# A change to a kernel

A Trainium2 kernel in raw Bass. Each change is traced through the code before it is run; then its result is given, and at the end why.

## The inputs

From the reference program:

~~~python
D_MODEL = 1024
BATCH = 1
SEQ = 512
DEPTH = 1
GRID_W = 64
CTX_LEN = 256
N_Q_HEADS = 8
N_KV_HEADS = 2
HEAD_DIM = 64
GROUP = N_Q_HEADS // N_KV_HEADS
ATTN_DIM = N_Q_HEADS * HEAD_DIM
KV_DIM = N_KV_HEADS * HEAD_DIM
CONV_DIM = D_MODEL - ATTN_DIM
MIX_DIM = ATTN_DIM + CONV_DIM
CONV_K = 3
OFF_K = ATTN_DIM
OFF_V = OFF_K + KV_DIM
OFF_B = OFF_V + KV_DIM
OFF_C = OFF_B + CONV_DIM
OFF_U = OFF_C + CONV_DIM
MIX_IN_DIM = OFF_U + CONV_DIM
D_FF = 2816
N_MOD = 9
ROPE_THETA = 10000.0
Q_BLOCK = 128
ATTN_SCALE = HEAD_DIM ** -0.5
EPS = 1e-6
D_MIX = D_MODEL
RET_HEADS = 4
RET_WIDTH = D_MIX // 2
RET_DK = RET_WIDTH // RET_HEADS
RET_DV = RET_WIDTH // RET_HEADS
GLA_HEADS = 4
GLA_WIDTH = D_MIX - RET_WIDTH
GLA_DV = GLA_WIDTH // GLA_HEADS
GLA_DK = GLA_DV // 2
GLA_RANK = 16
GLA_GATE_NORM = 16.0
CHUNK = 64
ROPE_BASE = 10000.0
N_KEYS = 128
N_EXPERTS = N_KEYS * N_KEYS
PEER_HEADS = 8
PEER_TOPK = 16
PEER_DQ = 256
PEER_BLOCK = 128
N_MOD_2 = 6
IN_COLS = sum(IN_SIZES)
def setup_inputs(seed=0):
    out = dict(first_inputs(seed))
    for name, value in second_inputs(seed + 1).items():
        if name != "x":
            out[name + "_2"] = value
    return out
def setup_inputs(seed=0):
    import zlib
    import numpy as np
    out = dict(_drawn_inputs(seed))
    spreads = {}
    factors = {'norm_ffn1': 4.836,
     'q_norm': 8.0,
     'k_norm': 8.0,
     'attn_out_norm': 3.888,
     'conv_out_norm': 3.896,
     'norm_ffn2': 5.283,
     'norm1_w_2': 5.11,
     'norm2_w_2': 4.561,
     'gla_gk_bias_f_2': 7.121,
     'gla_gk_bias_b_2': 7.716,
     'norm_f_w_2': 2.837}
    for name, (base, spread) in spreads.items():
        noise = np.random.default_rng([zlib.crc32(name.encode()), seed]).standard_normal(out[name].shape)
        drawn = base * np.exp(spread * noise) if base else spread * noise
        out[name] = __import__('jax').numpy.asarray(drawn.astype(out[name].dtype))
    for name, factor in factors.items():
        out[name] = (out[name] * factor).astype(out[name].dtype)
    return out
~~~

## The kernel

This version passes the check below. Parts that the changes do not touch are left out, as marked.

~~~python
from contextlib import ExitStack
import concourse.bass as bass
import numpy as np
from concourse import mybir
F32 = mybir.dt.float32
F32R = mybir.dt.float32r
U32 = mybir.dt.uint32
I32 = mybir.dt.int32
ALU = mybir.AluOpType
ACT = mybir.ActivationFunctionType
AX_X = mybir.AxisListType.X
ds = bass.ds
P = 128
D = 1024
# ... lines 15 to 17 left out
TC = T + C
# ... lines 19 to 23 left out
TILE = KD * P
SLOT = 4096
# ... lines 26 to 28 left out
MOD_COLS = 4 * P
# ... lines 30 to 37 left out
GLA_SCALE = 64 ** -0.5
CHUNK = 64
NCH = T // CHUNK
# ... lines 41 to 47 stand in the diff
for _name, _n in (("tokens", 6), ("ffn1_in", 44), ("ffn1_out", 16), ("q", 4), ("k", 1), ("v", 1), ("gb", 4), ("vT", 1),
                  ("gc", 4), ("u", 4), ("rope_q", 4), ("rope_k", 1), ("kdup", 2), ("scores", 32),
                  ("mix_out", 8), ("ffn2_in", 22), ("ffn2_out", 8), ("tokens2", 2), ("rq", 4), ("rk", 4),
                  ("rv", 8), ("rg", 4), ("gq", 2), ("gk", 2), ("gv", 8), ("gg", 4), ("lr", 1),
                  ("rope_r", 8), ("decay", 4), ("ret", 24), ("gla0", 9), ("gla1", 9), ("w_out", 8),
                  ("peer_q", 16), ("keys", 2), ("peer_s", 8), ("xb", 4), ("xtok", 4), ("rows", 2)):
    UNIT[_name] = _at
# ... lines 55 to 72 left out
ROWS = {}
# ... lines 74 to 82 left out
CONST = {}
# ... lines 84 to 89 left out
N_CONST = _at
# ... lines 91 to 97 left out
def constants():
    t = np.zeros((P, N_CONST), np.float32)
    def put(name, value):
        at, n = CONST[name]
# ... lines 102 to 140 left out
def build(nc, a, out):
    with ExitStack() as ctx:
        def sb(name, cols, dt=F32, parts=P):
            return ctx.enter_context(nc.sbuf_tensor(name, [parts, cols], dt))
        def sb_split(name, cols):
            at = -(-nc.sbuf_base // 32) * 32
# ... lines 147 to 149 left out
        def sem(name):
            return ctx.enter_context(nc.semaphore(name))
        acc = pb("acc", [P, 4, 512])
# ... lines 153 to 155 left out
        cst = sb("cst", N_CONST)
        resid = sb("resid", KD * TC)
        hid, hid_parts = sb_split("hid", 2 * KD * TC)
        wring, wring_parts = sb_split("wring", 2 * SLOT)
        modw = sb("modw", 2 * TILE)
        arena, arena_parts = sb_split("arena", 17148)
# ... lines 162 to 166 left out
        squares = sb("squares", 2 * TC)
        rstd = sb("rstd", TC)
        tmp = sb("tmp", TC)
# ... lines 170 to 174 left out
        modrows = sb("modrows", MOD_COLS)
        def c_(name, parts=P):
            at, n = CONST[name]
            return cst[0:parts, at:at + n]
        def v_(name, j=0, n=1):
            at = ROWS[name][0] + j
            return vec[:, at:at + n]
        ident, ones = c_("ident"), c_("ones")
# ... lines 183 to 205 left out
        def hi(at, *shape):
            n = int(np.prod(shape))
            v = hid[:, at:at + n]
            if len(shape) == 2:
                return v.rearrange("p (a b) -> p a b", a=shape[0])
            if len(shape) == 3:
                return v.rearrange("p (a b c) -> p a b c", a=shape[0], b=shape[1])
            return v
# ... lines 214 to 224 left out
        cos_pairs, sin_pairs = hi(0, T), hi(T, T)
# ... lines 226 to 228 left out
        gq = modw[:, 0:2 * T].rearrange("p (a t) -> p a t", a=2)
        lr = modw[0:32, 2 * T:2 * T + TC]
        dist, cos_halves, sin_halves = hi(0, N_DIST), hi(1152, T), hi(1664, T)
        DX, DC = hi(3072, 2, N_DX), hi(4864, 2, N_DC)
        la = hi(6144, 2 * 2, TC).rearrange("p (d a) t -> p d a t", d=2)
        retP = hi(9216, 2, T)
        gG, gE, gkt, gS = ar(6144, 2, TC), ar(7680, 2, TC), ar(9216, 2, T), ar(10240, 2, NCH, P)
        gla_decay = dec[:, 48:64].rearrange("p (a c) -> p a c", a=2)
# ... lines 237 to 260 stand in the diff
        tok_loaded, tok2_loaded = sem("tok_loaded"), sem("tok2_loaded")
        const_loaded, vec_loaded = sem("const_loaded"), sem("vec_loaded")
        dist_loaded, keys_loaded = sem("dist_loaded"), sem("keys_loaded")
        w_loaded = [sem(f"w_loaded{i}") for i in range(W_RING)]
        w_high, w_ready = sem("w_high"), sem("w_ready")
        f_loaded = [sem(f"f_loaded{i}") for i in range(2)]
# ... lines 267 to 273 stand in the diff
        rows_zeroed, vec_turned, vec_ready, cond_ready = sem("rows_zeroed"), sem("vec_turned"), sem("vec_ready"), sem("cond_ready")
        sq_ready, sq_used, rstd_ready = sem("sq_ready"), sem("sq_used"), sem("rstd_ready")
        h_scaled, h_ready, x1_ready = sem("h_scaled"), sem("h_ready"), sem("x1_ready")
        silu_ready = sem("silu_ready")
        dve_step, act_step = sem("dve_step"), sem("act_step")
        normed = sem("normed")
        copied = sem("copied")
        negmax_ready, exp_ready, prob_ready = sem("negmax_ready"), sem("exp_ready"), sem("prob_ready")
        probT_ready, probT_act, probT_dve = sem("probT_ready"), sem("probT_act"), sem("probT_dve")
        o_ready, o_copied = sem("o_ready"), sem("o_copied")
        mods_ready, conv_ready = sem("mods_ready"), sem("conv_ready")
        pairs_loaded, halves_loaded = sem("pairs_loaded"), sem("halves_loaded")
        decay_abs, decay_exp, la_ready, ln_ready = sem("decay_abs"), sem("decay_exp"), sem("la_ready"), sem("ln_ready")
# ... lines 287 to 297 stand in the diff
        out_stored, inv_ready = sem("out_stored"), sem("inv_ready")
        block = ctx.enter_context(nc.Block())
        class Tally:
            def __init__(self):
                self.sq = self.job = self.step = 0
        def pairs(eng, steps, body, first=0):
            for s in range(first):
                body(s // 2, s % 2)
            if steps // 2 > first // 2:
                with eng.Fori(first // 2, steps // 2) as i:
# ... lines 308 to 311 left out
        def emptied(eng, u):
            eng.wait_ge(acc_free[u % 2], u // 2 + CREDIT)
        @block.tensor
        def _(pe):
# ... lines 316 to 381 left out
                nc.tensor.matmul(bank, c_("zero"), cst[:, 0:512], start=True, stop=True)
# ... lines 383 to 389 left out
            def ffn_in(name, width, halves, h_before, mods=False):
# ... lines 391 to 393 left out
                def step(i, blk):
                    for q in range(units):
                        sub, hf = q // halves, q % halves
                        u0 = base + q
# ... lines 398 to 421 left out
                def step(i, p):
                    pe.wait_ge(f_loaded[p], i * 32 + (uses * 128 + 32))
                    for hf in range(halves):
                        u0 = base + p * halves + hf
                        b = 2 * (u0 % 2)
                        pe.wait_ge(acc_free[u0 % 2], i * halves + (u0 // 2 + 1))
                        for f in range(FT):
                            mm = product(acc[:, b, 0:width], Wf[:, p, f, :],
                                         ff[:, f, hf * width:(hf + 1) * width], f, FT - 1)
                        mm.then_inc(acc_ready, 1)
                    if mods:
                        mod_later(p, i + OUT_HALVES // 2, 1, i * 32 + 16 * (2 * FT + p + 1), stage=2 if isinstance(i, int) else 0)
# ... lines 434 to 596 left out
            for d in range(2):
# ... lines 598 to 608 left out
                for pr in range(2):
                    for hh in range(2):
                        h, at = 2 * pr + hh, pr * P + hh * 64
# ... lines 612 to 615 left out
                for pr in range(2):
                    b = begin(base + 3 + pr)
                    for c in range(NCH):
                        rows = slice(64 * (c % 2), 64 * (c % 2) + 64)
                        for hh in range(2):
                            h, at = 2 * pr + hh, pr * P + hh * 64
# ... lines 622 to 625 left out
                def gla_out(h):
                    emptied(pe, base + 5 + h)
                    for r in range(4):
                        nc.tensor.matmul(banks[h][:, r * P:(r + 1) * P], gv[:, r, h * P:(h + 1) * P],
                                         gP[:, h % 2, r * P:(r + 1) * P], start=(d == 0 and r == 0), stop=False,
                                         skip_group_check=True)
# ... lines 632 to 673 left out
            for t in range(4):
# ... lines 675 to 679 left out
                mm.then_inc(acc_ready, 1)
            for t in range(4):
                b = begin(UNIT["xtok"] + t)
                for j in range(KD):
                    mm = nc.tensor.transpose(acc[:, b + j // 4, (j % 4) * P:(j % 4 + 1) * P], x_[:, j, t * P:(t + 1) * P], ident)
                mm.then_inc(acc_ready, 1)
            pe.wait_ge(rowsrc_ready, 16)
            for w in range(2):
                b = begin(UNIT["rows"] + w)
                for j in range(KD):
                    mm = nc.tensor.matmul(acc[:, b + j // 4, (j % 4) * P:(j % 4 + 1) * P], rowsrc[:, (w * KD + j), :],
                                          ident, start=True, stop=True)
# ... lines 692 to 714 stand in the diff
            def link(ins):
                n.step += 1
                ins.then_inc(act_step, 1)
                act.wait_ge(act_step, n.step)
            def run(o, i, func, **kw):
                return nc.scalar.activation(o, i, func, **kw)
            def unit(u):
                act.wait_ge(acc_ready, u + 1)
                return 2 * (u % 2)
            def wide(b, cols=1024):
                return acc[:, b:b + 2, :].rearrange("p a n -> p (a n)")[:, 0:cols]
# ... lines 726 to 764 left out
            def silus(name, width, halves, mods=False):
                base, s0, units = UNIT[name], TILE_OF[name], 2 * halves
                def step(i, w=None):
                    for q in range(units):
                        u0 = base + q
                        act.wait_ge(acc_ready, i * units + (u0 + 1))
                        run(sg[:, u0 % 2, 0:width], acc[:, 2 * (u0 % 2), 0:width], ACT.Silu).then_inc(silu_ready, 1)
                        if q % halves == halves - 1 and not (isinstance(i, int) and i == FT // 2 - 1):
                            for m in range(2):
                                high_part(s0 + W_RING + 2 * (q // halves) + m, i)
                        if mods:
                            group, source = i * 2 + (FIRST_GROUPS + (q + 1) // 2), w
                            if isinstance(i, int):
                                source = a["w_ada"] if group < ADA_GROUPS else a["w_mod_2"]
                            if source is a["w_mod_2"]:
                                group = group - ADA_GROUPS
                            mod_load(source, group, (q + 1) % 2, i * units + (FIRST_HALVES + q + 1))
# ... lines 782 to 795 left out
            at, rows = ROWS["conv_w"]
            act.dma_start(rows1[at:at + rows, :], a["conv_w"].rearrange("l k (j q) -> (l k j) q", q=P)).then_inc(vec_loaded, 16)
            for name in ("q_norm", "k_norm"):
                for hf in range(2):
                    at = ROWS[name][0]
# ... lines 801 to 835 left out
            def take(name, t, o, func=ACT.Copy, cols=T):
                u = UNIT[name] + t
                b = unit(u)
                src = acc[:, b, 0:T] if cols == T else acc[:, b:b + 2, 0:HALF]
                run(o, src, func).then_inc(acc_free[u % 2], 1)
# ... lines 841 to 890 left out
            def heads(j):
                act.wait_ge(o_copied, 8)
                return mixT[:, j, :]
# ... lines 894 to 972 left out
            for h in range(4):
                def head(j, h=h):
                    act.wait_ge(o_copied, 9 + h)
                    return rq[:, h, :]
# ... lines 977 to 1004 left out
            for h in range(4):
                def head(j, h=h):
                    act.wait_ge(o_copied, 13 + h)
                    return og[:, h, :]
                stat(1, T, head, 17 + h)
# ... lines 1010 to 1014 left out
            shift(4, hi512r, lo512, ADA_TILES + 3 * KD, T, 3)
            for t in range(16):
# ... lines 1017 to 1028 stand in the diff
            for w, dst in enumerate((g2row, nfrow)):
# ... lines 1030 to 1060 stand in the diff
            n = Tally()
            V = nc.vector
            def link(ins):
                n.step += 1
                ins.then_inc(dve_step, 1)
                dve.wait_ge(dve_step, n.step)
            def unit(u):
                dve.wait_ge(acc_ready, u + 1)
                return 2 * (u % 2)
            def free(ins, u):
                ins.then_inc(acc_free[u % 2], 1)
            def wide(b, cols=1024):
                return acc[:, b:b + 2, :].rearrange("p a n -> p (a n)")[:, 0:cols]
# ... lines 1074 to 1078 left out
            def scale(norm, high, low, part, t, tile):
                kinds = ((0, 0, T), (1, T, TC))[:1 if t == T else 2]
                for j in range(KD + 1):
                    if j < KD:
                        for c, lo, up_to in kinds:
                            ins = V.scalar_tensor_tensor(low[:, j, lo:up_to], x_[:, j, lo:up_to], gain[:, norm, j, c:c + 1], rstd[:, lo:up_to],
                                                         ALU.mult, ALU.mult)
                        ins.then_inc(h_scaled, 1)
                    if j >= 1:
                        dve.wait_ge(h_high, 8 * norm + j)
                        for c, lo, up_to in kinds:
                            ins = V.scalar_tensor_tensor(part[:, j - 1, lo:up_to], low[:, j - 1, lo:up_to],
# ... lines 1091 to 1095 left out
            def modulation(stage, first, last, gain_of, half_of):
# ... lines 1097 to 1100 left out
                for norm, name, tile in gain_of:
                    ins = V.scalar_tensor_tensor(gain[:, norm], mod[:, tile:tile + KD, :], 1.0,
# ... lines 1103 to 1110 left out
            def swiglu(name, width, sides, done, mods=False):
                units, base = 2 * sides, UNIT[name]
                def step(i):
                    for q in range(units):
                        u0 = base + q
                        sub, hf = q // sides, q % sides
                        dve.wait_ge(silu_ready, i * units + (done + q + 1))
                        free(V.tensor_tensor(arena[:, ds(i * 2 * width * sides + (sub * sides + hf) * width, width)],
                                             sg[:, u0 % 2, 0:width], acc[:, 2 * (u0 % 2) + 1, 0:width], ALU.mult), u0)
                        if mods and q % 2 == 1:
                            mod_rows(misc[:, :], i * 2 + (FIRST_GROUPS + q // 2))
# ... lines 1122 to 1124 left out
            def residual(name, sides, ffn, mods=False):
                base = UNIT[name]
                def step(i, p):
                    for hf in range(sides):
                        u0 = base + p * sides + hf
                        dve.wait_ge(acc_ready, i * 2 * sides + (u0 + 1))
                        at, b = 0, 2 * (u0 % 2)
                        parts = [(0, 0, T)] if sides == 1 else [(0, 0, HALF)] if hf == 0 else [(0, HALF, T), (1, T, TC)]
                        for kind, lo, hi_ in parts:
                            x1 = resid[:, ds(i * 2 * TC + (p * TC + lo), hi_ - lo)]
                            ins = V.scalar_tensor_tensor(x1, acc[:, b, at:at + hi_ - lo],
                                                         halfg[:, ds(i * 4 + (16 * ffn + 2 * p + kind), 1)], x1,
                                                         ALU.mult, ALU.add)
                            at += hi_ - lo
                        free(ins, u0)
                    if mods and p == 1:
                        mod_rows(misc[:, :], i + OUT_HALVES // 2)
# ... lines 1142 to 1266 left out
            def take(name, t, o, src):
                u = UNIT[name] + t
                b = unit(u)
                free(V.tensor_copy(o, src(b)), u)
# ... lines 1271 to 1318 left out
            for d in range(2):
# ... lines 1320 to 1344 left out
                for pr in range(2):
# ... lines 1346 to 1349 left out
                    else:
                        ins = V.tensor_tensor(gE[:, pr, :], gG[:, pr, :], la[:, d, pr, :], ALU.subtract)
# ... lines 1352 to 1361 left out
                for pr in range(2):
                    u = base + 3 + pr
                    b = unit(u)
                    for i in range(NCH - 1):
                        c = order[i]
                        ins = V.scalar_tensor_tensor(gS[:, pr, order[i + 1], :], gS[:, pr, c, :], gla_decay[:, pr, c:c + 1],
# ... lines 1368 to 1390 left out
            scale(4, hi512r, lo512, lo512r, T, ADA_TILES + 3 * KD)
            for t in range(1, 16, 2):
                take("peer_q", t, pq[:, t, :], lambda b: acc[:, b, :])
            for g in range(2):
                take("keys", g, kTr[:, 8 * g:8 * g + 8, :], lambda b: wide(b).rearrange("p (j n) -> p j n", j=8))
            for g in range(2):
                emptied(dve, UNIT["keys"] + g)
            for w in range(2):
# ... lines 1399 to 1498 stand in the diff
            def low_part(s, turn=0):
                pool.wait_ge(w_high, turn * W_RING + (s + 1))
                p, cols = s % W_RING, 32 if s == TILE_OF["w_out"] - 1 else P
                nc.gpsimd.tensor_tensor(Wlor[:, p, :, 0:cols], Wlo[:, p, :, 0:cols], Whir[:, p, :, 0:cols],
                                        ALU.subtract).then_inc(w_ready, 1)
            rounds = (TILE_OF["w_out"] - 1) // W_RING
            with pool.Fori(0, rounds) as turn:
                for s in range(W_RING):
# ... lines 1507 to 1534 stand in the diff
            def features(w):
                return w.rearrange("(k p) n -> p k n", p=P)
            def tile_load(s, w, col, cols=P, free=None):
                if free is None:
                    free = TILE_FREE[s]
                if not isinstance(free, int) or free > 0:
                    sp.wait_ge(acc_ready, free)
                sp.dma_start(Wlo[:, s % W_RING, :, 0:cols], features(w)[:, :, ds(col, cols)]).then_inc(w_loaded[s % W_RING], 16)
            def stage_load(stage, w):
                n = w.shape[1]
                for col in range(0, n, P):
                    tile_load(TILE_OF[stage] + col // P, w, col, min(P, n - col))
            def ffn_in(name, w, halves):
                s0 = TILE_OF[name]
                def step(i):
                    for f in range(2):
                        for m in range(2):
                            s = s0 + 2 * f + m
                            free = TILE_FREE[s] if isinstance(i, int) else i * 2 * halves + (UNIT[name] + (f - 1) * halves)
                            tile_load(s, w, i * 256 + (f * P + m * FF), free=free)
# ... lines 1555 to 1558 left out
                def step(i, p):
                    it = i * 2 + p
                    if isinstance(i, int):
                        sp.wait_ge(acc_ready, UNIT[name])
                    else:
                        sp.wait_ge(acc_ready, it * units + (UNIT[name] - units))
                    for m in range(2):
                        f = slice(11 * m, 11 * m + 11)
                        sp.dma_start(Wf[:, p, f, :], w.rearrange("(f p) n -> p f n", p=P)[:, f, ds(it * P, P)]).then_inc(f_loaded[p], 16)
# ... lines 1568 to 1572 left out
            for name in ("c", "c_ctx", "norm_ffn1", "norm_mix", "attn_out_norm", "conv_out_norm", "norm_ffn2",
                         "final_norm", "c_2", "c_ctx_2", "norm1_w_2", "norm2_w_2", "norm_f_w_2",
                         "gla_gk_bias_f_2", "gla_gk_bias_b_2"):
                at, rows = ROWS[name]
# ... lines 1577 to 1587 left out
            for r in range(2):
                sp.dma_start(tok2[:, r, :], a["ctx_2"][0][r * P:(r + 1) * P, :]).then_inc(tok2_loaded, 16)
# ... lines 1590 to 1592 left out
            sp.wait_ge(acc_ready, UNIT["rope_r"])
            sp.dma_start(hid[:, 1152:1152 + 2 * T], a["rope"][:, 2 * T:4 * T]).then_inc(halves_loaded, 16)
            sp.dma_start(dist, a["dist"]).then_inc(dist_loaded, 16)
            stage_load("w_out", a["w_out_2"][0])
            sp.wait_ge(acc_ready, UNIT["w_out"] + 1)
            for m, name in enumerate(("peer_k1_2", "peer_k2_2")):
                sp.dma_start(knat.rearrange("p (h m) n -> p h m n", m=2)[:, :, m, :],
                             a[name][0].rearrange("h n d -> n h d")).then_inc(keys_loaded, 16)
# ... lines 1601 to 1607 stand in the diff
    from concourse.bass_utils import run_bass_kernel_spmd
    nc = bacc.Bacc("TRN2", target_bir_lowering=False, num_devices=1)
    arrays, aps = {}, {}
# ... lines 1611 to 1614 left out
    out = nc.dram_tensor("out", (1, T, D), F32, kind="ExternalOutput").ap()
# ... lines 1616 to 1618 left out
~~~

## The check

Each version is built for the chip and then run in the instruction-level simulator with its race detector on. The run must end, and the outputs must be finite and agree with the reference within bounds. A version can fail by a data race, a semaphore race, a deadlock, NaN or inf, wrong values, a read of memory that it has not written, or a refusal by the build. The simulator fills memory that was never written with NaN and refuses most reads of bytes that still belong to an earlier tile.

## Change 1, to the kernel above

~~~diff
--- before.py
+++ after.py
@@ -41,7 +41,10 @@
 GATE_NORM = 16.0
 PEER_H, PEER_K, N_KEYS = 8, 16, 128
 SLOTS = PEER_H * PEER_K
-RING = 8
+N_HEADS = 4 * PEER_H
+N_PICKS = N_HEADS * PEER_K
+BATCH = 4
+SEARCH_PARTS = 14
 CREDIT = 2
 UNIT = {}
 _at = 0
@@ -237,24 +240,27 @@
         gkd, gkd_tok, gqz, gP = hi(0, 2, TC), hi(1536, 6, 256), hi(3072, 4, T), hi(5120, 2, T)
         og = hi(10240, 4, T)
         pq, s_all, xb = ar(0, 16, T), ar(8192, 4, 2048), ar(0, 4, D)
-        down = wring[:, :].rearrange("p (s n) -> p s n", s=RING)
-        up = [arena[:, 4096 + D * i:4096 + D * (i + 1)] for i in range(4)] + [hid[:, 6144 + D * i:6144 + D * (i + 1)] for i in range(4)]
+        down = [wring[:, D * i:D * (i + 1)] for i in range(8)] + [arena[:, 4096 + D * i:4096 + D * (i + 1)] for i in range(4)]
+        up = ([modw[:, D * i:D * (i + 1)] for i in range(2)] + [hid[:, 4096 + D * i:4096 + D * (i + 1)] for i in range(6)]
+              + [resid[:, D * i:D * (i + 1)] for i in range(2, 6)])
+        N_DOWN, N_UP, LEAD = len(down), len(up), 8
         knat, kTr = hi(4096, 16, P), modw[:, 0:2048].rearrange("p (a n) -> p a n", a=16)
         xtok = hi(0, 4, D)
-        diag, rowsrc = hi(4096, 16, P), hi(4096, 16, P)
+        rowsrc = hi(4096, 16, P)
+        diag = ([squares[:, 1024 + P * i:1024 + P * (i + 1)] for i in range(4)] + [modrows[:, P * i:P * (i + 1)] for i in range(4)]
+                + [tmp[:, P * i:P * (i + 1)] for i in range(4)])
+        N_DIAG = len(diag)
         g2row, nfrow = resid[:, 0:D], resid[:, D:2 * D]
-        junk, fin = resid[:, 2 * D:3 * D], resid[:, 3 * D:4 * D]
         idx_all = squares[:, 0:512].bitcast(U32)
         g_all = squares[:, 512:1024]
         def pm(at, n):
             return hid[:, 10240 + at:10240 + at + n]
-        s_cur, s_less = pm(0, 256), pm(256, 256)
+        s_less = pm(256, 256)
         onehot = pm(512, 512)
         key_top, key_at = pm(1024, 32), pm(1056, 32).bitcast(U32)
         key_no, chosen = pm(1088, 32), pm(1120, 32)
         cand_at, cand_half = pm(1152, 16).bitcast(U32), pm(1168, 32).bitcast(U32)
         cand_no = pm(1200, 32)
-        stage = [pm(1232 + 16 * i, 16).bitcast(U32) for i in range(2)]
         p_top, p_exp, p_dot, p_act, p_w = (pm(1264 + 16 * i, 16) for i in range(5))
         p_neg, p_sum, p_inv, p_ssq, p_std, p_rstd = (pm(1344 + i, 1) for i in range(6))
         cand, cand_less = pm(1360, 256), pm(1616, 256)
@@ -267,7 +273,6 @@
         h_high, y_high, y_ready = sem("h_high"), sem("y_high"), sem("y_ready")
         mod_loaded = sem("mod_loaded")
         first_loaded = [sem(f"first_loaded{i}") for i in range(FIRST_HALVES)]
-        pool_go = sem("pool_go")
         mod_half_done, modrows_ready, mod_turned = sem("mod_half_done"), sem("modrows_ready"), sem("mod_turned")
         acc_ready = sem("acc_ready")
         acc_free = [sem(f"acc_free{i}") for i in range(2)]
@@ -287,11 +292,11 @@
         dist_arg, dist_exp, dist_done = sem("dist_arg"), sem("dist_exp"), sem("dist_done")
         gla_arg, gla_exp, gla_kd, gla_qk = sem("gla_arg"), sem("gla_exp"), sem("gla_kd"), sem("gla_qk")
         gla_states, gla_o = sem("gla_states"), sem("gla_o")
-        rowsrc_ready, tile_read, tile_done = sem("rowsrc_ready"), sem("tile_read"), sem("tile_done")
-        down_loaded = [sem(f"down_loaded{i}") for i in range(RING)]
-        up_loaded = [sem(f"up_loaded{i}") for i in range(RING)]
-        idx_ready, stage_ready = sem("idx_ready"), sem("stage_ready")
-        top_ready, p_exp_ready, topk_step, dve_go = sem("top_ready"), sem("p_exp_ready"), sem("topk_step"), sem("dve_go")
+        rowsrc_ready, tile_read = sem("rowsrc_ready"), sem("tile_read")
+        down_loaded = [sem(f"down_loaded{i}") for i in range(N_DOWN)]
+        up_loaded = [sem(f"up_loaded{i}") for i in range(N_UP)]
+        idx_ready = sem("idx_ready")
+        top_ready, p_exp_ready, topk_step = sem("top_ready"), sem("p_exp_ready"), sem("topk_step")
         dots_done, gelu_ready, weights_ready = sem("dots_done"), sem("gelu_ready"), sem("weights_ready")
         diag_ready, up_used = sem("diag_ready"), sem("up_used")
         ssq_ready, fstd_ready, fin_ready = sem("ssq_ready"), sem("fstd_ready"), sem("fin_ready")
@@ -692,23 +697,18 @@
                 mm.then_inc(acc_ready, 1)
             emptied(pe, UNIT["rows"])
             emptied(pe, UNIT["rows"] + 1)
-            for t in range(4):
-                b = 2 * (t % 2)
+            def weighted(n):
+                b, at = 2 * (n // SLOTS % 2), n % SLOTS
+                pe.wait_ge(diag_ready, n + 1)
+                pe.wait_ge(up_loaded[n % N_UP], 16 * (n // N_UP + 1))
+                for hf in range(2):
+                    mm = nc.tensor.matmul(acc[:, b + hf, :], diag[n % N_DIAG], up[n % N_UP][:, hf * 512:(hf + 1) * 512],
+                                          start=(at == 0), stop=(at == SLOTS - 1))
+                mm.then_inc(up_used, 1)
+            for t in range(4):
                 pe.wait_ge(tile_read, t + 1)
-                for hf in range(2):
-                    nc.tensor.matmul(acc[:, b + hf, :], c_("zero"), cst[:, 0:512], start=True, stop=False, skip_group_check=True)
-                with pe.Fori(0, PEER_H) as h:
-                    i = h + t * PEER_H
-                    for k in range(PEER_K):
-                        pe.wait_ge(diag_ready, i * PEER_K + (k + 1))
-                        pe.wait_ge(up_loaded[k % RING], i * 32 + (16 * (k // RING) + 16))
-                        for hf in range(2):
-                            mm = nc.tensor.matmul(acc[:, b + hf, :], diag[:, k, :], up[k % RING][:, hf * 512:(hf + 1) * 512],
-                                                  start=False, stop=False, skip_group_check=True)
-                        mm.then_inc(up_used, 1)
-                for hf in range(2):
-                    mm = nc.tensor.matmul(acc[:, b + hf, :], c_("zero"), cst[:, 0:512], start=False, stop=True, skip_group_check=True)
-                mm.then_inc(tile_done, 1)
+                for n in range(t * SLOTS, (t + 1) * SLOTS):
+                    weighted(n)
         @block.scalar
         def _(act):
             n = Tally()
@@ -1017,12 +1017,12 @@
                 if t % 2 == 0:
                     take("peer_q", t, pq[:, t, :])
                 ahead(TILE_OF["peer_q"] + t)
-            for u0 in range(0, 8, 2):
+            for u0 in range(8):
                 u = UNIT["peer_s"] + u0
                 b = unit(u)
-                run(s_all[:, u0 // 2, 0:1024], wide(b), ACT.Copy).then_inc(acc_free[u % 2], 1)
+                run(s_all[:, u0 // 2, 1024 * (u0 % 2):1024 * (u0 % 2) + 1024], wide(b), ACT.Copy).then_inc(acc_free[u % 2], 1)
             for name, dst in (("xb", xb), ("xtok", xtok)):
-                for t in range(0, 4, 2):
+                for t in range(4):
                     u = UNIT[name] + t
                     b = unit(u)
                     run(dst[:, t, :], wide(b), ACT.Copy).then_inc(acc_free[u % 2], 1)
@@ -1030,31 +1030,32 @@
                 u = UNIT["rows"] + w
                 b = unit(u)
                 run(dst, wide(b), ACT.Copy).then_inc(acc_free[u % 2], 1)
-            def softmax_exp(count):
-                act.wait_ge(top_ready, count)
+            def softmax_exp(i):
+                act.wait_ge(top_ready, i + 1)
                 run(p_exp, p_top, ACT.Exp, bias=p_neg, accum_out=p_sum).then_inc(p_exp_ready, 1)
-            def expert_weights(i):
-                act.wait_ge(dots_done, (i + 1) * PEER_K + RING)
-                run(p_act, p_dot, ACT.Gelu).then_inc(gelu_ready, 1)
-                act.wait_ge(weights_ready, i + 1)
-                for k in range(PEER_K):
-                    act.wait_ge(up_used, i * PEER_K + (k + 1))
-                    run(diag[:, k, :], ident, ACT.Copy, scale=p_w[:, k:k + 1]).then_inc(diag_ready, 1)
-            def expert_heads(first, last):
-                with act.Fori(first, last) as i:
-                    softmax_exp(i + 2)
-                    expert_weights(i)
+            def expert_weights(i, b):
+                part = slice(b * BATCH, (b + 1) * BATCH)
+                first = i * PEER_K + b * BATCH
+                act.wait_ge(dots_done, first + BATCH)
+                run(p_act[:, part], p_dot[:, part], ACT.Gelu).then_inc(gelu_ready, 1)
+                act.wait_ge(weights_ready, first // BATCH + 1)
+                for n in range(first, first + BATCH):
+                    if n >= N_DIAG:
+                        act.wait_ge(up_used, n - N_DIAG + 1)
+                    run(diag[n % N_DIAG], ident, ACT.Copy, scale=p_w[:, n % PEER_K:n % PEER_K + 1]).then_inc(diag_ready, 1)
             def final_std(t):
                 act.wait_ge(ssq_ready, t + 1)
                 run(p_std, p_ssq, ACT.Sqrt, scale=1.0 / D, bias=c_("eps")).then_inc(fstd_ready, 1)
+            softmax_exp(0)
             softmax_exp(1)
-            for t in range(4):
-                first = t * PEER_H
-                expert_heads(first, first + 1)
-                if t:
-                    final_std(t - 1)
-                expert_heads(first + 1, first + PEER_H - (t == 3))
-            expert_weights(4 * PEER_H - 1)
+            for i in range(N_HEADS):
+                for b in range(3):
+                    expert_weights(i, b)
+                if i + 2 < N_HEADS:
+                    softmax_exp(i + 2)
+                expert_weights(i, 3)
+                if i % PEER_H == 1 and i > PEER_H:
+                    final_std(i // PEER_H - 1)
             final_std(3)
         @block.vector
         def _(dve):
@@ -1399,100 +1400,183 @@
                 for j in range(KD):
                     col = mod[:, ADA_TILES + 5 * KD + j, 0:1] if w == 0 else v_("norm_f_w_2", j)
                     V.tensor_scalar(rowsrc[:, w * KD + j, :], ones, col, None, ALU.mult).then_inc(rowsrc_ready, 1)
-            for u0 in range(1, 8, 2):
-                take("peer_s", u0, s_all[:, u0 // 2, 1024:2048], wide)
-            TOPK_STEPS = 14
-            def topk(i):
-                done = [0]
-                def step(ins):
-                    done[0] += 1
-                    ins.then_inc(topk_step, 1)
-                    dve.wait_ge(topk_step, i * TOPK_STEPS + done[0])
-                    dve.sem_inc(dve_go, 1)
-                side = [slice(0, P), slice(P, 2 * P)]
-                step(V.tensor_copy(s_cur, arena[:, ds(i * 256 + 8192, 256)]))
+            def tops(i, part):
+                dve.wait_ge(topk_step, i * SEARCH_PARTS + part)
+            def side(i, m):
+                at = i % PEER_H * 256 + m * P
+                return s_all[:, i // PEER_H, at:at + P]
+            def side_less(m):
+                return s_less[:, m * P:(m + 1) * P]
+            def best_keys(i):
                 for m in range(2):
-                    ins = V.max(key_top[:, 16 * m:16 * m + 8], s_cur[:, side[m]])
-                step(ins)
+                    ins = V.max(key_top[:, 16 * m:16 * m + 8], side(i, m))
+                ins.then_inc(topk_step, 1)
+            def without_best_keys(i):
+                tops(i, 1)
                 for m in range(2):
-                    V.max_index(key_at[:, 16 * m:16 * m + 8], key_top[:, 16 * m:16 * m + 8], s_cur[:, side[m]])
-                    ins = V.match_replace(s_less[:, side[m]], key_top[:, 16 * m:16 * m + 8], s_cur[:, side[m]], -3e38)
-                step(ins)
+                    V.max_index(key_at[:, 16 * m:16 * m + 8], key_top[:, 16 * m:16 * m + 8], side(i, m))
+                    ins = V.match_replace(side_less(m), key_top[:, 16 * m:16 * m + 8], side(i, m), -3e38)
+                ins.then_inc(topk_step, 1)
+            def next_keys(i):
+                tops(i, 2)
                 for m in range(2):
-                    ins = V.max(key_top[:, 16 * m + 8:16 * m + 16], s_less[:, side[m]])
-                step(ins)
+                    ins = V.max(key_top[:, 16 * m + 8:16 * m + 16], side_less(m))
+                ins.then_inc(topk_step, 1)
+            def candidates(i):
+                tops(i, 3)
                 for m in range(2):
-                    V.max_index(key_at[:, 16 * m + 8:16 * m + 16], key_top[:, 16 * m + 8:16 * m + 16], s_less[:, side[m]])
-                step(V.tensor_tensor(cand.rearrange("p (a b) -> p a b", a=16), key_top[:, 0:16].unsqueeze(2).to_broadcast([P, 16, 16]),
-                                     key_top[:, 16:32].unsqueeze(1).to_broadcast([P, 16, 16]), ALU.add))
+                    V.max_index(key_at[:, 16 * m + 8:16 * m + 16], key_top[:, 16 * m + 8:16 * m + 16], side_less(m))
+                V.tensor_tensor(cand.rearrange("p (a b) -> p a b", a=16), key_top[:, 0:16].unsqueeze(2).to_broadcast([P, 16, 16]),
+                                key_top[:, 16:32].unsqueeze(1).to_broadcast([P, 16, 16]), ALU.add).then_inc(topk_step, 1)
+            def best_pairs(i):
+                tops(i, 4)
                 V.tensor_copy(key_no, key_at)
-                step(V.max(p_top[:, 0:8], cand))
+                V.max(p_top[:, 0:8], cand).then_inc(topk_step, 1)
+            def without_best_pairs(i):
+                tops(i, 5)
                 V.max_index(cand_at[:, 0:8], p_top[:, 0:8], cand)
-                step(V.match_replace(cand_less, p_top[:, 0:8], cand, -3e38))
-                step(V.max(p_top[:, 8:16], cand_less))
-                V.tensor_scalar(p_neg, p_top[:, 0:1], -1.0, None, ALU.mult).then_inc(top_ready, 1)
-                step(V.max_index(cand_at[:, 8:16], p_top[:, 8:16], cand_less))
+                V.match_replace(cand_less, p_top[:, 0:8], cand, -3e38).then_inc(topk_step, 1)
+            def next_pairs(i):
+                tops(i, 6)
+                V.tensor_scalar(p_neg, p_top[:, 0:1], -1.0, None, ALU.mult)
+                V.max(p_top[:, 8:16], cand_less).then_inc(top_ready, 1)
+                dve.sem_inc(topk_step, 1)
+            def places(i):
+                dve.wait_ge(top_ready, i + 1)
+                V.max_index(cand_at[:, 8:16], p_top[:, 8:16], cand_less).then_inc(topk_step, 1)
+            def halves_of_places(i):
+                tops(i, 8)
                 V.tensor_scalar(cand_half[:, 0:16], cand_at, 4, None, ALU.logical_shift_right)
-                step(V.tensor_scalar(cand_half[:, 16:32], cand_at, 15, None, ALU.bitwise_and))
-                step(V.tensor_copy(cand_no, cand_half))
-                pick = onehot.rearrange("p (k j) -> p k j", k=32)
-                step(V.tensor_tensor(pick, cand_no.unsqueeze(2).to_broadcast([P, 32, 16]),
-                                     c_("iota16").unsqueeze(1).to_broadcast([P, 32, 16]), ALU.is_equal))
+                V.tensor_scalar(cand_half[:, 16:32], cand_at, 15, None, ALU.bitwise_and).then_inc(topk_step, 1)
+            def numbers_of_places(i):
+                tops(i, 9)
+                V.tensor_copy(cand_no, cand_half).then_inc(topk_step, 1)
+            pick = onehot.rearrange("p (k j) -> p k j", k=32)
+            def one_hots(i):
+                tops(i, 10)
+                V.tensor_tensor(pick, cand_no.unsqueeze(2).to_broadcast([P, 32, 16]),
+                                c_("iota16").unsqueeze(1).to_broadcast([P, 32, 16]), ALU.is_equal).then_inc(topk_step, 1)
+            def picked_keys(i):
+                tops(i, 11)
                 for m in range(2):
                     half = pick[:, 16 * m:16 * m + 16, :]
                     ins = V.tensor_tensor(half, half, key_no[:, 16 * m:16 * m + 16].unsqueeze(1).to_broadcast([P, 16, 16]), ALU.mult)
-                step(ins)
-                step(V.tensor_reduce(chosen, pick, AX_X, ALU.add))
-                V.scalar_tensor_tensor(idx_all[:, ds(i * PEER_K, PEER_K)], chosen[:, 0:16], float(N_KEYS), chosen[:, 16:32],
+                ins.then_inc(topk_step, 1)
+            def key_numbers(i):
+                tops(i, 12)
+                V.tensor_reduce(chosen, pick, AX_X, ALU.add).then_inc(topk_step, 1)
+            def expert_numbers(i):
+                tops(i, 13)
+                V.scalar_tensor_tensor(idx_all[:, i * PEER_K:(i + 1) * PEER_K], chosen[:, 0:16], float(N_KEYS), chosen[:, 16:32],
                                        ALU.mult, ALU.add).then_inc(idx_ready, 1)
-                assert done[0] == TOPK_STEPS
+                dve.sem_inc(topk_step, 1)
             def softmax(i):
                 dve.wait_ge(p_exp_ready, i + 1)
-                dve.sem_inc(dve_go, 1)
                 V.reciprocal(p_inv, p_sum).then_inc(inv_ready, 1)
                 dve.wait_ge(inv_ready, i + 1)
-                V.tensor_scalar(g_all[:, ds(i * PEER_K, PEER_K)], p_exp, p_inv, None, ALU.mult)
-            def dots(t, i):
-                for s in range(PEER_K):
-                    dve.wait_ge(down_loaded[s % RING], i * 32 + 16 * (s // RING + 1))
-                    V.scalar_tensor_tensor(down[:, s % RING, :], down[:, s % RING, :], 1.0, xb[:, t, :], ALU.mult, ALU.mult,
-                                           accum_out=p_dot[:, s:s + 1]).then_inc(dots_done, 1)
-            def weights(i):
-                dve.wait_ge(gelu_ready, i + 1)
-                V.tensor_tensor(p_w, p_act, g_all[:, ds(i * PEER_K, PEER_K)], ALU.mult).then_inc(weights_ready, 1)
+                V.tensor_scalar(g_all[:, i * PEER_K:(i + 1) * PEER_K], p_exp, p_inv, None, ALU.mult)
+            def first_search(i):
+                best_keys(i)
+                without_best_keys(i)
+                next_keys(i)
+                candidates(i)
+                best_pairs(i)
+                without_best_pairs(i)
+                next_pairs(i)
+                places(i)
+                halves_of_places(i)
+                numbers_of_places(i)
+                one_hots(i)
+                picked_keys(i)
+                key_numbers(i)
+                expert_numbers(i)
+            def dot(i, s):
+                n = i * PEER_K + s
+                rows = down[n % N_DOWN]
+                dve.wait_ge(down_loaded[n % N_DOWN], 16 * (n // N_DOWN + 1))
+                V.scalar_tensor_tensor(rows, rows, 1.0, xb[:, i // PEER_H, :], ALU.mult, ALU.mult,
+                                       accum_out=p_dot[:, s:s + 1]).then_inc(dots_done, 1)
+            def weights(i, b):
+                part = slice(b * BATCH, (b + 1) * BATCH)
+                dve.wait_ge(gelu_ready, i * (PEER_K // BATCH) + b + 1)
+                V.tensor_tensor(p_w[:, part], p_act[:, part], g_all[:, i * PEER_K + b * BATCH:i * PEER_K + (b + 1) * BATCH],
+                                ALU.mult).then_inc(weights_ready, 1)
             def finish(t):
-                dve.wait_ge(tile_done, t + 1)
-                if t:
-                    dve.wait_ge(out_stored, t * 16)
-                V.tensor_tensor(fin, acc[:, 2 * (t % 2):2 * (t % 2) + 2, :].rearrange("p a n -> p (a n)"), g2row,
+                sum_, res = xb[:, t, :], xtok[:, t, :]
+                dve.wait_ge(up_used, (t + 1) * SLOTS)
+                V.tensor_tensor(sum_, acc[:, 2 * (t % 2):2 * (t % 2) + 2, :].rearrange("p a n -> p (a n)"), g2row,
                                 ALU.mult).then_inc(tile_read, 1)
                 dve.wait_ge(tile_read, CREDIT + t + 1)
-                link(V.tensor_tensor(fin, fin, xtok[:, t, :], ALU.add))
-                V.scalar_tensor_tensor(junk, fin, 1.0, fin, ALU.mult, ALU.mult, accum_out=p_ssq).then_inc(ssq_ready, 1)
+                link(V.tensor_tensor(res, res, sum_, ALU.add))
+                V.scalar_tensor_tensor(sum_, res, 1.0, res, ALU.mult, ALU.mult, accum_out=p_ssq).then_inc(ssq_ready, 1)
                 dve.wait_ge(fstd_ready, t + 1)
                 link(V.reciprocal(p_rstd, p_std))
-                V.scalar_tensor_tensor(fin, fin, p_rstd, nfrow, ALU.mult, ALU.mult).then_inc(fin_ready, 1)
-            def heads(t, first, last):
-                with dve.Fori(t * PEER_H + first, t * PEER_H + last) as i:
-                    topk(i + 1)
-                    dots(t, i)
-                    softmax(i + 1)
-                    weights(i)
+                V.scalar_tensor_tensor(res, res, p_rstd, nfrow, ALU.mult, ALU.mult).then_inc(fin_ready, 1)
+            def head(i):
+                j = i + 2
+                more = j < N_HEADS
+                dot(i, 0)
+                if more:
+                    best_keys(j)
+                dot(i, 1)
+                if more:
+                    without_best_keys(j)
+                dot(i, 2)
+                if more:
+                    next_keys(j)
+                dot(i, 3)
+                if more:
+                    candidates(j)
+                weights(i, 0)
+                dot(i, 4)
+                if more:
+                    best_pairs(j)
+                dot(i, 5)
+                if more:
+                    without_best_pairs(j)
+                dot(i, 6)
+                if more:
+                    next_pairs(j)
+                dot(i, 7)
+                if more:
+                    places(j)
+                weights(i, 1)
+                dot(i, 8)
+                if more:
+                    halves_of_places(j)
+                dot(i, 9)
+                if more:
+                    numbers_of_places(j)
+                dot(i, 10)
+                if more:
+                    one_hots(j)
+                dot(i, 11)
+                if more:
+                    picked_keys(j)
+                weights(i, 2)
+                dot(i, 12)
+                if more:
+                    key_numbers(j)
+                dot(i, 13)
+                if more:
+                    expert_numbers(j)
+                dot(i, 14)
+                if more:
+                    softmax(j)
+                dot(i, 15)
+                weights(i, 3)
             emptied(dve, UNIT["peer_s"])
-            topk(0)
-            for name, dst in (("xb", xb), ("xtok", xtok)):
-                for t in range(1, 4, 2):
-                    take(name, t, dst[:, t, :], wide)
+            emptied(dve, UNIT["peer_s"] + 1)
+            first_search(0)
+            softmax(0)
+            first_search(1)
+            softmax(1)
             for w in range(2):
                 emptied(dve, UNIT["rows"] + w)
-            softmax(0)
-            for t in range(4):
-                heads(t, 0, 1)
-                if t:
-                    finish(t - 1)
-                heads(t, 1, PEER_H - (t == 3))
-            dots(3, 4 * PEER_H - 1)
-            weights(4 * PEER_H - 1)
+            for i in range(N_HEADS):
+                head(i)
+                if i % PEER_H == 1 and i > PEER_H:
+                    finish(i // PEER_H - 1)
             finish(3)
         @block.gpsimd
         def _(pool):
@@ -1507,28 +1591,27 @@
                     low_part(s, turn)
             for s in range(rounds * W_RING, N_TILES):
                 low_part(s)
-            pool.sem_inc(dots_done, RING)
-            pool.sem_inc(up_used, PEER_K)
-            with pool.Fori(0, 2 * PEER_H) as pair:
-                for p in range(2):
-                    i = pair * 2 + p
-                    pool.wait_ge(idx_ready, i + 1)
-                    pool.sem_inc(pool_go, 1)
-                    nc.gpsimd.tensor_copy(stage[p], idx_all[:, ds(i * PEER_K, PEER_K)]).then_inc(stage_ready, 1)
-                    pool.wait_ge(stage_ready, i + 1)
-                    pool.sem_inc(pool_go, 1)
-                    for s in range(PEER_K):
-                        pool.wait_ge(dots_done, i * PEER_K + (s + 1))
-                        pool.sem_inc(pool_go, 1)
-                        nc.gpsimd.indirect_dma_start(down[:, s % RING, :], None, a["peer_down_2"][0],
-                                                     bass.IndirectOffsetOnAxis(ap=stage[p][:, s:s + 1], axis=0)
-                                                     ).then_inc(down_loaded[s % RING], 16)
-                    for s in range(PEER_K):
-                        pool.wait_ge(up_used, i * PEER_K + (s + RING + 1))
-                        pool.sem_inc(pool_go, 1)
-                        nc.gpsimd.indirect_dma_start(up[s % RING], None, a["peer_up_2"][0],
-                                                     bass.IndirectOffsetOnAxis(ap=stage[p][:, s:s + 1], axis=0)
-                                                     ).then_inc(up_loaded[s % RING], 16)
+            def gather_down(n):
+                if n % PEER_K == 0:
+                    pool.wait_ge(idx_ready, n // PEER_K + 1)
+                if n >= N_DOWN:
+                    pool.wait_ge(dots_done, n - N_DOWN + 1)
+                nc.gpsimd.indirect_dma_start(down[n % N_DOWN], None, a["peer_down_2"][0],
+                                             bass.IndirectOffsetOnAxis(ap=idx_all[:, n:n + 1], axis=0)
+                                             ).then_inc(down_loaded[n % N_DOWN], 16)
+            def gather_up(n):
+                if n >= N_UP:
+                    pool.wait_ge(up_used, n - N_UP + 1)
+                nc.gpsimd.indirect_dma_start(up[n % N_UP], None, a["peer_up_2"][0],
+                                             bass.IndirectOffsetOnAxis(ap=idx_all[:, n:n + 1], axis=0)
+                                             ).then_inc(up_loaded[n % N_UP], 16)
+            for n in range(LEAD):
+                gather_down(n)
+            pool.wait_ge(acc_ready, UNIT["rows"] + 2)
+            for n in range(N_PICKS):
+                if n + LEAD < N_PICKS:
+                    gather_down(n + LEAD)
+                gather_up(n)
         @block.sync
         def _(sp):
             sp.sem_inc(tile_read, CREDIT)
@@ -1601,7 +1684,7 @@
             stage_load("peer_q", a["peer_w_q_2"][0])
             for t in range(4):
                 sp.wait_ge(fin_ready, t + 1)
-                sp.dma_start(out[0][t * P:(t + 1) * P, :], fin).then_inc(out_stored, 16)
+                sp.dma_start(out[0][t * P:(t + 1) * P, :], xtok[:, t, :]).then_inc(out_stored, 16)
             sp.wait_ge(out_stored, 4 * 16)
 def kernel(**inputs):
     import concourse.bacc as bacc
~~~

### Trace

1. The diff, hunk by hunk.
 - Constants: `RING` goes; `N_HEADS` = 32, `N_PICKS` = 512, `BATCH` = 4 and `SEARCH_PARTS` = 14 come.
 - Views: `down` has 12 slots, `up` 12, `diag` 12; `s_cur`, `stage`, `junk` and `fin` go.
 - Semaphores: `pool_go`, `tile_done`, `stage_ready` and `dve_go` go; the down and up semaphores grow to 12 each.
 - PE: unrolled `weighted(n)` in banks 2*(t%2) and the next one, with real start and stop flags.
 - ACT: takes every unit of peer_s, xb and xtok; weights run in batches of 4.
 - DVE: the search is cut into 14 parts interleaved with dots; `finish` works in xb and xtok.
 - Pool: unrolled gathers, indexed straight from `idx_all`.
 - SP: stores `xtok[:, t, :]`.

2. Extents of the new views. `down` is wring 0..8191 (allocated 2*4096 = 8192) and arena 4096..8191. `up` is modw 0..2047 (2*TILE = 2048), hid 4096..10239, and resid 2048..6143. With 8*768 = 6144 columns in resid, the last slice ends exactly at its edge. `diag` is squares 1024..1535 of 1536, modrows 0..511 of 512, and tmp 0..511 of 768. xtok is hid 0..4095, `pm` starts at hid 10240, g2row and nfrow fill resid 0..2047, xb is arena 0..4095, and s_all is arena 8192..16383. Nothing live overlaps.

3. Who used those bytes before? Among others, kTr is in modw, rowsrc and knat in hid 4096..6143, x_ in resid, pq in arena 0..8191. PE reads kTr and pq for peer_s, x_ for xtok, and rowsrc for rows. Pool has `pool.wait_ge(acc_ready, UNIT["rows"] + 2)` before any up gather and before `gather_down(8)`. The Trainium skill says matmuls complete in program order, so that count covers all those reads. The eight gathers ahead of the wait touch only wring and follow idx_ready 1. That comes after DVE passed `emptied(dve, UNIT["peer_s"])`, hence after the peer_q products. Closed. The `diag` homes served norms and modulation, whose results feed peer_q before ACT gets here; the detailed lines are left out.

4. Can the units deadlock with ACT taking them all? PE order is peer_s, four xb, four xtok, two rows, and ACT copies in that same order. Each copy increments `acc_free[u % 2]` once, as the split takers did, so totals are unchanged. rowsrc is written by DVE before its search, so PE's `rowsrc_ready` 16 does not depend on the search. No cycle.

5. Does DVE read s_all, xb and xtok before ACT wrote them? Heads 0 and 1 read s_all[:, 0, 0:512], written by peer_s unit 0, for which DVE waits. Before `head(0)` DVE waits for both rows units, and ACT copied xb, xtok and the remaining s_all before those. Head 8 onwards reads s_all[:, 1..3]; covered.

6. The `topk_step` count, head 0: best_keys 1, without_best_keys 2, next_keys 3, candidates 4, best_pairs 5, without_best_pairs 6, a sequencer `sem_inc` 7, places 8, halves 9, numbers 10, one_hots 11, picked 12, key_numbers 13, a `sem_inc` 14. Is the early `sem_inc` dangerous, since a sequencer increment does not mean the engine finished? Before the seventh, `tops(i, 6)` has waited for six, so the value is exactly 6. No wait uses 7: `places` waits for `top_ready`, carried by the max itself. The fourteenth follows `tops(i, 13)`, and idx_ready sits on the instruction that writes the index. Head 1 counts 15 to 28, and head 31 ends at 448. Consistent.

7. Read-after-write inside the search. best_pairs copies key_at, whose writer precedes the tensor_tensor carrying step 4. halves reads cand_at from parts 6 and 8, both waited. picked_keys reads `pick` (step 11) and key_no (before step 5). Each has a completion wait.

8. Single buffers. p_top: best_pairs(j+1) comes a head after softmax(j), which waited `p_exp_ready` j+1, so ACT has read it. p_exp: ACT rewrites it only after top_ready j+1, which DVE signals after its softmax(j-1) read. p_dot batch b: DVE passed gelu_ready in weights(i, b) before dot(i+1). p_act: ACT waits weights_ready before going on. p_w: weights(i+1, b) waits for a gelu that ACT runs after the diag copies of (i, b). g_all is written two heads before use, with dots_done and gelu_ready between. idx_all columns are written once. All closed.

9. Rings. down slot n%12: gather n waits dots_done n-11, that is dot n-12 finished. up slot: gather n waits up_used n-11. diag: ACT waits up_used n-11. For n = 12 each waits 1; for n = 511 each waits 500. Load waits are 16*(n//12+1): n = 511 is slot 7, round 42, 688, after 43 loads. Only one gather per semaphore is in flight, so partial DMA counts cannot mix.

10. Does Pool's order block anyone? Pool issues down(n+8) before up(n). dot(i, 12) needs down(16i+12), behind up(16i+3), which waits up_used 16i-8; those diags belong to head i-1. down(16i) waits idx_ready i+1; that search ran in head i-2, or up front for 0 and 1. ACT's `softmax_exp(i+2)` follows batch 2, after DVE's dot 11, and DVE waits for it after dot 14; top_ready came after dot 6. The diag for 16i+11 needs up_used 16i, all of the previous head. No cycle. The last head has `more` false and ACT skips its exp for i = 30 and 31 alike.

11. `finish`: after heads 9, 17, 25 and at the end, in DVE and ACT alike. finish(0) waits up_used 128; diag 127 came in head 7, and its up gather needs down(135), so dots_done 124. PE's tile_read waits are 1 and 2 from SP's credit, then 3 and 4 after finish(0) and finish(1). So PE writes banks 2 and 3 while DVE reads 0 and 1. The removed `tile_done` is replaced by the up_used count on the last matmul. sum_ overwrites xb tile t only after its dots, and no two tiles share a result buffer, so the dropped `out_stored` wait is not needed.

12. PE accumulation: start at at == 0 and stop at 127, each half in its own bank. One start clears its bank's bits and 127 matmuls add; the old zero matmuls are not needed. Values keep the old arithmetic.

13. Names: `n` inside `dot` and `expert_weights` is local, so `link`'s Tally survives. Semaphores rise by four net. No removed name shows up in the printed lines outside the diff; the left-out ones cannot be checked.

14. Weighing: no fault was found. The riskiest access is the up gather into resid, modw and rowsrc, closed by Pool's acc_ready wait for rows + 2. The `sem_inc` on topk_step comes next, closed by the exact waits around it. The forecast is a pass, with residual doubt over earlier users of tmp and modrows that are not printed.

Verdict before the run: it passes the check (chance of passing: 85 in 100).

### Result

The version passed the check. It also gave the right result on a Trainium2 chip.

## Why change 1 passed

A near version deadlocked:

~~~text
DeadlockException: Deadlock detected!
simulate(): machine quiescent with 20 timeline(s) still parked — deadlock:
  core 0 I-12762: parked on SemWait { wait: SyncWait { sync_type: semaphore, id: 174, ant_name: Some("tile_done"), wait_mode: sem_ge_imm, wait_value: Some(1), wait_reg: None }, receive_overhead_ns: 7 }
  core 0 I-15996: parked on SemWait { wait: SyncWait { sync_type: semaphore, id: 203, ant_name: Some("dots_done"), wait_mode: sem_ge_imm, wait_value: Some(161), wait_reg: None }, receive_overhead_ns: 8 }
[cut]
~~~

From that version to this one:

~~~diff
--- before.py
+++ after.py
@@ -293,5 +293,5 @@
         gla_arg, gla_exp, gla_kd, gla_qk = sem("gla_arg"), sem("gla_exp"), sem("gla_kd"), sem("gla_qk")
         gla_states, gla_o = sem("gla_states"), sem("gla_o")
-        rowsrc_ready, tile_read, tile_done = sem("rowsrc_ready"), sem("tile_read"), sem("tile_done")
+        rowsrc_ready, tile_read = sem("rowsrc_ready"), sem("tile_read")
         down_loaded = [sem(f"down_loaded{i}") for i in range(N_DOWN)]
         up_loaded = [sem(f"up_loaded{i}") for i in range(N_UP)]
@@ -1504,5 +1504,5 @@
             def finish(t):
                 sum_, res = xb[:, t, :], xtok[:, t, :]
-                dve.wait_ge(tile_done, t + 1)
+                dve.wait_ge(up_used, (t + 1) * SLOTS)
                 V.tensor_tensor(sum_, acc[:, 2 * (t % 2):2 * (t % 2) + 2, :].rearrange("p a n -> p (a n)"), g2row,
                                 ALU.mult).then_inc(tile_read, 1)
~~~

The easiest place to break was the handover of a finished token tile from the tensor engine to `finish`. The change removes `mm.then_inc(tile_done, 1)` along with the closing zero matmuls, so no printed line increments `tile_done` any more. `finish` must therefore wait on something that still counts. `dve.wait_ge(up_used, (t + 1) * SLOTS)` does, because `mm.then_inc(up_used, 1)` sits on the second matmul of every pick. The removed `pool.sem_inc(up_used, PEER_K)` no longer adds to it, so 128 means 128 finished picks. The Trainium skill says matmuls complete in program order, so both banks are then complete.

The near version kept `dve.wait_ge(tile_done, t + 1)`. Its message shows `tile_done` parked at 1, which is `finish(0)`. That call follows `head(9)`, when 10 * 16 = 160 dots are issued. The other printed park, `dots_done` at 161, is likely `gather_down(172)`: 172 - 12 + 1 = 161. It needs the first dot of head 10, which stands behind the stuck `finish(0)`.

The rule comes from the code and the message: a wait whose only increment was deleted never ends. The rest of the parked list is cut.

The trace in hindsight. The forecast was right. Step 11 decided it: "The removed `tile_done` is replaced by the up_used count on the last matmul", with its numbers 128, 135 and 124 correct on recount.

Step 8 is false in "g_all is written two heads before use": `softmax(0)` and `softmax(1)` both run just before `head(0)`, so head 0 has no head between and head 1 has one. The `gelu_ready` wait still stands between, so nothing breaks. Its "best_pairs(j+1) comes a head after softmax(j)" also fails for j = 0, since `first_search(1)` directly follows `softmax(0)`; the order of the two still holds.

Step 13 is too broad in "No removed name shows up in the printed lines outside the diff": `stage` stands in `def modulation(stage, first, last, gain_of, half_of):` and `def stage_load(stage, w):`. There it is a parameter of the function, so the removed view is not used.

Steps 3 and 13 rested on left-out lines: where `x_` lies, earlier users of the `diag` homes, and other uses of removed names. The pass settles these doubts for the simulated run, and the chip run gave the right result. Step 14 ranked other accesses as riskiest; no run shows those failing.

To carry over. When a rewrite deletes the instruction that carried a semaphore's increment, search for every wait on that semaphore. Then recount the replacement semaphore's value at that point, including any starting credit that was removed.
